# Final norm tail: order and grouping of the matmuls that form the mean-square columns of each token half

A Trainium2 kernel in raw Bass, reviewed for correctness before it was run.

## The reference

~~~python
import jax, jax.numpy as jnp
from jax import lax
import numpy as np
D_MODEL = 1024
BATCH = 1
SEQ = 512
DEPTH = 2
DEC_BATCH = 1
DEC_SEQ = 64
PAST_LEN = 128
CHUNK = 64
N_MIXERS = 2
N_POOL_LAYERS = (DEPTH + 1) // N_MIXERS
N_MLSTM_LAYERS = DEPTH // N_MIXERS
POOL_WINDOWS = (2, 4, 8, 16)
POOL_GROUPS = len(POOL_WINDOWS)
POOL_GROUP_WIDTH = D_MODEL // POOL_GROUPS
POOL_HIST = max(POOL_WINDOWS) - 1
MLSTM_HEADS = 4
MLSTM_DQK = D_MODEL // (2 * MLSTM_HEADS)
MLSTM_DV = D_MODEL // MLSTM_HEADS
MLSTM_QK = MLSTM_HEADS * MLSTM_DQK
MLSTM_V = MLSTM_HEADS * MLSTM_DV
MLSTM_IN = 2 * MLSTM_QK + 2 * MLSTM_V + 2 * MLSTM_HEADS
D_FF = 2816
EPS = 1e-6
kernel_name = 'pool_mlstm_macaron_stream_step'
def _rmsnorm(x, g):
    x32 = x.astype(jnp.float32)
    y = x32 * lax.rsqrt(jnp.mean(x32 * x32, axis=-1, keepdims=True) + EPS) * g.astype(jnp.float32)
    return y.astype(x.dtype)
def _swiglu(u, w_in, w_out):
    h = u @ w_in
    a, b = h[..., :D_FF], h[..., D_FF:]
    return (jax.nn.silu(a) * b) @ w_out
def _pool_mixer(u, hist, pos0, w_pool, b_pool, scale):
    B, S, _ = u.shape
    ext = jnp.concatenate([hist.astype(u.dtype), u], axis=1)
    ext32 = ext.astype(jnp.float32)
    csum = jnp.pad(jnp.cumsum(ext32, axis=1), ((0, 0), (1, 0), (0, 0)))
    pos = pos0 + jnp.arange(S)
    hi = csum[:, POOL_HIST + 1:POOL_HIST + 1 + S]
    means = []
    for g, w in enumerate(POOL_WINDOWS):
        c = slice(g * POOL_GROUP_WIDTH, (g + 1) * POOL_GROUP_WIDTH)
        lo = csum[:, POOL_HIST + 1 - w:POOL_HIST + 1 - w + S, c]
        cnt = jnp.minimum(pos + 1, w).astype(jnp.float32)
        means.append((hi[..., c] - lo) / cnt[None, :, None])
    d = jnp.concatenate(means, axis=-1) - ext32[:, POOL_HIST:]
    d = d.reshape(B, S, POOL_GROUPS, POOL_GROUP_WIDTH)
    y = jnp.einsum('bsgc,gce->bsge', d, w_pool.astype(jnp.float32)).reshape(B, S, D_MODEL)
    y = (y + b_pool.astype(jnp.float32)) * scale.astype(jnp.float32)
    return y.astype(u.dtype), ext[:, -POOL_HIST:]
def _mlstm_cell(q, k, v, log_i, log_f, C0, n0, m0):
    B, S, H, _ = q.shape
    L = min(CHUNK, S)
    NC = S // L
    def blocks(a):
        a = a.reshape((B, NC, L, H) + a.shape[3:])
        return jnp.moveaxis(a, (1, 3), (0, 2))
    causal = jnp.tril(jnp.ones((L, L), dtype=bool))
    def step(carry, xs):
        C, n, m = carry
        qc, kc, vc, ic, fc = xs
        b = jnp.cumsum(fc, axis=-1)
        log_d = jnp.where(causal, b[..., :, None] - b[..., None, :] + ic[..., None, :], -jnp.inf)
        log_state = b + m[..., None]
        m_t = jnp.maximum(jnp.max(log_d, axis=-1), log_state)
        w_intra = jnp.exp(log_d - m_t[..., None])
        w_state = jnp.exp(log_state - m_t)
        s = jnp.einsum('bhtd,bhsd->bhts', qc, kc) * w_intra
        num = jnp.einsum('bhts,bhsv->bhtv', s, vc) + w_state[..., None] * jnp.einsum('bhvd,bhtd->bhtv', C, qc)
        den = jnp.sum(s, axis=-1) + w_state * jnp.einsum('bhd,bhtd->bht', n, qc)
        h = num / jnp.maximum(jnp.abs(den), jnp.exp(-m_t))[..., None]
        m_new = m_t[..., -1]
        w_carry = jnp.exp(b[..., -1] + m - m_new)
        w_write = jnp.exp(b[..., -1:] - b + ic - m_new[..., None])
        C_new = w_carry[..., None, None] * C + jnp.einsum('bhsv,bhsd->bhvd', vc * w_write[..., None], kc)
        n_new = w_carry[..., None] * n + jnp.einsum('bhs,bhsd->bhd', w_write, kc)
        return (C_new, n_new, m_new), h
    init = (C0.astype(jnp.float32), n0.astype(jnp.float32), m0.astype(jnp.float32))
    xs = (blocks(q), blocks(k), blocks(v), blocks(log_i), blocks(log_f))
    (C, n, m), h = lax.scan(step, init, xs)
    h = jnp.moveaxis(h, (0, 2), (1, 3)).reshape(B, S, H, MLSTM_DV)
    return h, (C, n, m)
def _mlstm_mixer(u, C0, n0, m0, w_in, b_i, b_f, g_norm, w_out):
    B, S, _ = u.shape
    p = u @ w_in
    o0 = 2 * MLSTM_QK + MLSTM_V
    g0 = o0 + MLSTM_V
    q = p[..., :MLSTM_QK].astype(jnp.float32).reshape(B, S, MLSTM_HEADS, MLSTM_DQK) * (MLSTM_DQK ** -0.5)
    k = p[..., MLSTM_QK:2 * MLSTM_QK].astype(jnp.float32).reshape(B, S, MLSTM_HEADS, MLSTM_DQK)
    v = p[..., 2 * MLSTM_QK:o0].astype(jnp.float32).reshape(B, S, MLSTM_HEADS, MLSTM_DV)
    o = p[..., o0:g0].astype(jnp.float32)
    log_i = p[..., g0:g0 + MLSTM_HEADS].astype(jnp.float32) + b_i.astype(jnp.float32)
    log_f = jax.nn.log_sigmoid(p[..., g0 + MLSTM_HEADS:].astype(jnp.float32) + b_f.astype(jnp.float32))
    h, state = _mlstm_cell(q, k, v, log_i, log_f, C0, n0, m0)
    h = h * lax.rsqrt(jnp.mean(h * h, axis=-1, keepdims=True) + EPS)
    h = h.reshape(B, S, MLSTM_V) * g_norm.astype(jnp.float32)
    y = (jax.nn.sigmoid(o) * h).astype(u.dtype) @ w_out
    return y, state
def _trunk(x, pool_hist, mC, mn, mm, pos0, norm_ffn1, ffn1_w_in, ffn1_w_out, norm_mix, pool_w, pool_b,
           pool_scale, mlstm_w_in, mlstm_b_i, mlstm_b_f, mlstm_norm, mlstm_w_out, norm_ffn2, ffn2_w_in,
           ffn2_w_out, norm_final):
    pool_new, C_new, n_new, m_new = [], [], [], []
    for i in range(DEPTH):
        j = i // N_MIXERS
        x = x + 0.5 * _swiglu(_rmsnorm(x, norm_ffn1[i]), ffn1_w_in[i], ffn1_w_out[i])
        u = _rmsnorm(x, norm_mix[i])
        if i % N_MIXERS == 0:
            y, hist = _pool_mixer(u, pool_hist[j], pos0, pool_w[j], pool_b[j], pool_scale[j])
            pool_new.append(hist.astype(pool_hist.dtype))
        else:
            y, (C, n, m) = _mlstm_mixer(u, mC[j], mn[j], mm[j], mlstm_w_in[j], mlstm_b_i[j], mlstm_b_f[j],
                                        mlstm_norm[j], mlstm_w_out[j])
            C_new.append(C.astype(mC.dtype))
            n_new.append(n.astype(mn.dtype))
            m_new.append(m.astype(mm.dtype))
        x = x + y
        x = x + 0.5 * _swiglu(_rmsnorm(x, norm_ffn2[i]), ffn2_w_in[i], ffn2_w_out[i])
    return _rmsnorm(x, norm_final), jnp.stack(pool_new), jnp.stack(C_new), jnp.stack(n_new), jnp.stack(m_new)
def setup_inputs(seed: int = 0) -> dict:
    key = jax.random.key(seed)
    ks = jax.random.split(key, 24)
    f32 = jnp.float32
    def nrm(k, shape, scale):
        return jax.random.normal(k, shape, f32) * scale
    b_f = jnp.broadcast_to(jnp.linspace(3.0, 6.0, MLSTM_HEADS, dtype=f32), (N_MLSTM_LAYERS, MLSTM_HEADS))
    return {
        'x_prompt': nrm(ks[0], (BATCH, SEQ, D_MODEL), 1.0),
        'x_sample': nrm(ks[1], (DEC_BATCH, DEC_SEQ, D_MODEL), 1.0),
        'state_pool': nrm(ks[2], (N_POOL_LAYERS, DEC_BATCH, POOL_HIST, D_MODEL), 1.0),
        'state_mlstm_C': nrm(ks[3], (N_MLSTM_LAYERS, DEC_BATCH, MLSTM_HEADS, MLSTM_DV, MLSTM_DQK), 0.1),
        'state_mlstm_n': nrm(ks[4], (N_MLSTM_LAYERS, DEC_BATCH, MLSTM_HEADS, MLSTM_DQK), 0.1),
        'state_mlstm_m': nrm(ks[5], (N_MLSTM_LAYERS, DEC_BATCH, MLSTM_HEADS), 0.5),
        'norm_ffn1': 1.0 + nrm(ks[6], (DEPTH, D_MODEL), 0.05),
        'ffn1_w_in': nrm(ks[7], (DEPTH, D_MODEL, 2 * D_FF), D_MODEL ** -0.5),
        'ffn1_w_out': nrm(ks[8], (DEPTH, D_FF, D_MODEL), D_FF ** -0.5),
        'norm_mix': 1.0 + nrm(ks[9], (DEPTH, D_MODEL), 0.05),
        'pool_w': nrm(ks[10], (N_POOL_LAYERS, POOL_GROUPS, POOL_GROUP_WIDTH, POOL_GROUP_WIDTH), POOL_GROUP_WIDTH ** -0.5),
        'pool_b': nrm(ks[11], (N_POOL_LAYERS, D_MODEL), 0.02),
        'pool_scale': 1.0 + nrm(ks[12], (N_POOL_LAYERS, D_MODEL), 0.1),
        'mlstm_w_in': nrm(ks[13], (N_MLSTM_LAYERS, D_MODEL, MLSTM_IN), D_MODEL ** -0.5),
        'mlstm_b_i': nrm(ks[14], (N_MLSTM_LAYERS, MLSTM_HEADS), 0.1),
        'mlstm_b_f': b_f + nrm(ks[15], (N_MLSTM_LAYERS, MLSTM_HEADS), 0.1),
        'mlstm_norm': 1.0 + nrm(ks[16], (N_MLSTM_LAYERS, MLSTM_V), 0.05),
        'mlstm_w_out': nrm(ks[17], (N_MLSTM_LAYERS, MLSTM_V, D_MODEL), MLSTM_V ** -0.5),
        'norm_ffn2': 1.0 + nrm(ks[18], (DEPTH, D_MODEL), 0.05),
        'ffn2_w_in': nrm(ks[19], (DEPTH, D_MODEL, 2 * D_FF), D_MODEL ** -0.5),
        'ffn2_w_out': nrm(ks[20], (DEPTH, D_FF, D_MODEL), D_FF ** -0.5),
        'norm_final': 1.0 + nrm(ks[21], (D_MODEL,), 0.05),
    }
def reference(x_prompt, x_sample, state_pool, state_mlstm_C, state_mlstm_n, state_mlstm_m, norm_ffn1,
              ffn1_w_in, ffn1_w_out, norm_mix, pool_w, pool_b, pool_scale, mlstm_w_in, mlstm_b_i, mlstm_b_f,
              mlstm_norm, mlstm_w_out, norm_ffn2, ffn2_w_in, ffn2_w_out, norm_final):
    weights = (norm_ffn1, ffn1_w_in, ffn1_w_out, norm_mix, pool_w, pool_b, pool_scale, mlstm_w_in, mlstm_b_i,
               mlstm_b_f, mlstm_norm, mlstm_w_out, norm_ffn2, ffn2_w_in, ffn2_w_out, norm_final)
    B = x_prompt.shape[0]
    zero_pool = jnp.zeros((N_POOL_LAYERS, B, POOL_HIST, D_MODEL), state_pool.dtype)
    zero_C = jnp.zeros((N_MLSTM_LAYERS, B, MLSTM_HEADS, MLSTM_DV, MLSTM_DQK), state_mlstm_C.dtype)
    zero_n = jnp.zeros((N_MLSTM_LAYERS, B, MLSTM_HEADS, MLSTM_DQK), state_mlstm_n.dtype)
    zero_m = jnp.zeros((N_MLSTM_LAYERS, B, MLSTM_HEADS), state_mlstm_m.dtype)
    y_prompt, pool_p, C_p, n_p, m_p = _trunk(x_prompt, zero_pool, zero_C, zero_n, zero_m, 0, *weights)
    y_sample, pool_s, C_s, n_s, m_s = _trunk(x_sample, state_pool, state_mlstm_C, state_mlstm_n,
                                             state_mlstm_m, PAST_LEN, *weights)
    return (y_prompt, y_sample, pool_p, C_p, n_p, m_p, pool_s, C_s, n_s, m_s)
_drawn_inputs = setup_inputs
def setup_inputs(seed=0):
    import zlib
    import numpy as np
    out = dict(_drawn_inputs(seed))
    spreads = {}
    factors = {'state_mlstm_n': 8.0, 'state_mlstm_m': 8.0, 'mlstm_norm': 3.12}
    for name, (base, spread) in spreads.items():
        noise = np.random.default_rng([zlib.crc32(name.encode()), seed]).standard_normal(out[name].shape)
        drawn = base * np.exp(spread * noise) if base else spread * noise
        out[name] = __import__('jax').numpy.asarray(drawn.astype(out[name].dtype))
    for name, factor in factors.items():
        out[name] = (out[name] * factor).astype(out[name].dtype)
    return out
~~~

## The kernel before

This version passed the check below.

Parts that the change does not touch are left out, as marked.

~~~python
import concourse.bass as bass
from concourse import mybir
P = 128
D_MODEL = 1024
DT = D_MODEL // P
KP = DT // 2
SEQ, DEC_SEQ = 512, 64
TOK = SEQ + DEC_SEQ
HALF = TOK // 2
D_FF = 2816
FT = D_FF // P
PAIRS = FT // 2
HIST = 15
GROUPS = 4
U_STRIDE = (TOK + HIST + 15) // 16 * 16
IN, NEXT, START, LAST, BAND = 0, 128, 128 + HIST, 128 + 2 * HIST, 128 + 2 * HIST + DEC_SEQ
HEADS = 4
DV = 256
C_ROW = (HEADS * (DV + 1) * 4 + 31) // 32 * 32
CH = 128
NB = SEQ // CH + 1
EPS = 1e-6
N_PROJ = 3 * DT
ENTRY = 4 * P
RING = 8
OUT_UNIT = (6, 5)
PIECES = ("nB11", "T1", "nB21", "nB22", "nT3", "T2", "nT4")
MOVING = {"M1": "nB11", "M2": "nB21", "M3": "nB22", "M4": "nT4", "M5": "T1", "M6": "T2", "M7": "nT3"}
# ... lines 29 to 40 left out
COLD, WARM = product_orders()
def order_of(f, ph):
    return COLD if f < 2 and ph == 0 else WARM
ROOT_AT = (6, 6, 4, 4)
TURN_ROOT_AT = ((8, 9, 10, 11), (8, 9, 10, 11), (5, 6, 7, 8), (5, 6, 7, 8))
PARTS = ((0, 2), (2, 4), (4, 7))
# ... lines 47 to 99 left out
AT, KEYS, PLACE, LEAVES, RAW_AFTER, SLOT, TURN = unit_tables()
U_POOL, U_M, U_MOUT, U_END = AT["pool", 0], AT["gates",], AT["mout", 0], len(KEYS)
def encoder_step(nc, a):
    F32, F32R = mybir.dt.float32, mybir.dt.float32r
    ALU, ACT = mybir.AluOpType, mybir.ActivationFunctionType
# ... lines 105 to 135 left out
    tmp = sb("tmp", [P, 2, TOK], at=rows_at)
    sumsq, sq = sb("sumsq", [P, TOK], at=rows_at + 2 * TOK * 4), sb("sq", [P, TOK], at=rows_at + 3 * TOK * 4)
    side_at = region(7 * HALF * 4)
    side = sb("side", [P, 7, HALF], at=side_at)
# ... lines 140 to 152 left out
    pool_bs = sb("pool_bs", [P, DT])
    mean_w = sb("mean_w", [P, P])
    warm = sb("warm", [P, 1])
    rms_col = sb("rms_col", [P, 40])
# ... lines 157 to 201 left out
    ps = nc.alloc_psum_tensor("ps", [P, 8, 512], F32)
# ... lines 203 to 239 left out
    h_hi_ready, h_ready = sem("h_hi_ready"), sem("h_ready")
    sq_step, sumsq_ready = sem("sq_step"), sem("sumsq_ready")
    sq_last, sumsq_full, sq8_made = sem("sq_last"), sem("sumsq_full"), sem("sq8_made")
    hist_psum, hist_root, hist_rms = sem("hist_psum"), sem("hist_root"), sem("hist_rms")
# ... lines 244 to 257 left out
    N_POOL, N_MIX, N_FINAL = 1, 4, 6
    THIRD = HALF // 3
    SQ_FINAL = (2 * DT - 4) + 3 * (2 * DT - 2)
    GROUPS_OUT = (((0, 4), (4, 8)), ((0, 3), (3, 6), (6, 8)))
    SUM_TURN = {N_POOL: 1, 3: 2, N_MIX: 3, 5: 4, N_FINAL: 5}
    def even_stage(f, kp):
        if f is ffn_b and kp >= 2:
            return halves((xt if kp == 2 else sq)[:, :])
        return stage(f, kp)[:, 0:2, :]
    def stage(f, kp):
# ... lines 268 to 284 left out
    out_psum, out_read = sem("out_psum"), sem("out_read")
    act_order, squares = sem("act_order"), sem("squares")
    var_ready, root_done, scale_ready, h_scaled = (
        sem("var_ready"), sem("root_done"), sem("scale_ready"), sem("h_scaled"))
    og_ready, u_free = sem("og_ready"), sem("u_free")
    y_psum, y_read, y_hi, y_lo = sem("y_psum"), sem("y_read"), sem("y_hi"), sem("y_lo")
    out_ready, x_scaled = sem("out_ready"), sem("x_scaled")
    half_out, half_added, half_squared = sem("half_out"), sem("half_added"), sem("half_squared")
    half_mean, half_root, half_diag, half_spread = (
        sem("half_mean"), sem("half_root"), sem("half_diag"), sem("half_spread"))
    SAMPLE_COL = 39
# ... lines 296 to 306 left out
    AFTER_V = [[("cols", 0), ("mb", 0)], [("mb", 1), ("mb", 2)], [("mb", 3), ("vt", 0)],
               [("vt", 1), ("sk", 0)], [("vt", 2), ("sk", 1)], [("vt", 3), ("sk", 2)],
               [("vt", 4), ("vt", 5), ("sk", 3)], [("vt", 6), ("sk", 4)], [("vt", 7)]]
    ITEM_AT = [sum(map(len, AFTER_V[:t])) for t in range(10)]
    ALL_ITEMS = sum(AFTER_V, [])
# ... lines 312 to 314 left out
    IN_O = [(("vt", 7), ("upd", 0)), (("out", 0), ("upd", 1)), (("out", 1), ("upd", 2)),
            (("out", 2), ("upd", 3)), (("out", 3), ("upd", 4)), (("out", 4), None),
            (None, None), (None, None)]
    ROUNDS = [(0, 2, CH), (2, 4, CH), (4, 5, DEC_SEQ)]
    BEFORE_ROOT = [2, 4, 5]
# ... lines 320 to 322 left out
    with block as block:
        @block.sync
        def _(sp):
# ... lines 326 to 409 left out
            for h in range(2):
                at = slice(h * HALF, (h + 1) * HALF)
                for first, end in GROUPS_OUT[h]:
                    count += 1
# ... lines 414 to 417 left out
        def _(pool):
            pool.memset(mean_w[:, :], 1.0 / D_MODEL).then_inc(mean_made, 1)
            pool.dma_start(vecs[:, :, :], a["vecs"]).then_inc(consts_landed, 16)
            pool.dma_start(gate_b[:, :], a["gate_b"]).then_inc(consts_landed, 16)
# ... lines 422 to 430 left out
            steps = [0]
            def square(j, first, last, done=sumsq_ready):
                if first:
                    pool.tensor_tensor(sumsq[:, :], x[:, j, :], x[:, j, :], ALU.mult).then_inc(sq_step, 1)
                    steps[0] += 1
                    return
                pool.wait_ge(sq_step, steps[0])
                pool.tensor_tensor(sq[:, :], x[:, j, :], x[:, j, :], ALU.mult).then_inc(sq_step, 1)
                steps[0] += 1
                pool.wait_ge(sq_step, steps[0])
                add = pool.tensor_tensor(sumsq[:, :], sumsq[:, :], sq[:, :], ALU.add)
                if last:
                    add.then_inc(done, 1)
# ... lines 444 to 536 left out
        def _(act):
# ... lines 538 to 540 left out
            act.wait_ge(mean_made, 1)
            act.activation(warm[:, :], mean_w[:, 0:1], ACT.Copy)
            def hi(u):
                if SLOT[u] is not None:
# ... lines 545 to 619 left out
            def last_square(norm):
                act.activation(warm[:, :], eps_col[:, :], ACT.Sqrt)
                act.wait_ge(x_ready, DT * (norm + 1))
                act.wait_ge(sumsq_ready, SUM_TURN[norm])
                act.activation(sq[:, :], x[:, DT - 1, :], ACT.Square).then_inc(sq_last, 1)
            def root_cols(norm, n):
                act.wait_ge(norm_psum, norm + 1)
# ... lines 627 to 859 left out
            for j in range(DT):
# ... lines 861 to 863 left out
                elif middle:
                    c = middle[1]
                    _, L = block_cols(c)
                    act.wait_ge(out_read, c + 1)
                    for h in range(HEADS):
                        last = act.activation(junk[0:L, :], v_one[0:L, c, h, 0:DV], ACT.Square,
                                              accum_out=ssum[0:L, c, h:h + 1])
                        if h < HEADS - 1:
                            last.then_inc(act_order, 1)
                            order += 1
                            act.wait_ge(act_order, order)
                    last.then_inc(squares, 1)
                if j - 1 in BEFORE_ROOT:
                    r = BEFORE_ROOT.index(j - 1)
# ... lines 878 to 924 left out
            def scale_tile(j):
                act.wait_ge(sq_step, SQ_FINAL + max(1, 2 * j))
                act.activation(x[:, j, :], x[:, j, :], ACT.Copy, scale=gains[:, N_FINAL, j:j + 1]) \
                    .then_inc(x_scaled, 1)
            def square_half(h):
                at = slice(h * HALF, (h + 1) * HALF)
                act.wait_ge(half_added, h + 1)
                act.activation(sq[:, at], x[:, DT - 1, at], ACT.Square).then_inc(half_squared, 1)
            def root_half(h):
                act.wait_ge(half_mean, h + 1)
                act.activation(rms_col[0:THIRD, 3 * h:3 * h + 3], ps[0:THIRD, 2 * h, 0:3], ACT.Sqrt,
                               bias=eps_col[0:THIRD, :]).then_inc(half_root, 1)
            def scale_half(h):
                at = slice(h * HALF, (h + 1) * HALF)
                act.wait_ge(half_squared, h + 1)
                act.activation(x[:, DT - 1, at], x[:, DT - 1, at], ACT.Copy,
                               scale=gains[:, N_FINAL, DT - 1:DT]).then_inc(x_scaled, 1)
            for j in range(DT):
                ahead(ffn_d.unit(1, "out", j, 0))
# ... lines 944 to 947 left out
            act.activation(warm[:, :], eps_col[:, :], ACT.Sqrt)
            act.wait_ge(sumsq_ready, SUM_TURN[N_FINAL])
            square_half(0)
            scale_tile(DT - 2)
# ... lines 952 to 957 left out
        def _(dve):
# ... lines 959 to 1023 left out
            def add_last(norm):
                dve.wait_ge(sq_last, 1)
                dve.wait_ge(sumsq_ready, SUM_TURN[norm])
                dve.tensor_tensor(sumsq[:, :], sumsq[:, :], sq[:, :], ALU.add).then_inc(sumsq_full, 1)
            def rstd_of(norm):
                dve.wait_ge(norm_root, norm + 1)
                dve.reciprocal(rstd[:, :], rstd[:, :]).then_inc(rstd_ready, 1)
                dve.wait_ge(rstd_ready, norm + 1)
            def rstd_part(norm, q):
                dve.wait_ge(norm_root, norm + 1)
                at = slice(q * (TOK // 4), (q + 1) * (TOK // 4))
                part = dve.reciprocal(rstd[:, at], rstd[:, at])
                if q == 3:
# ... lines 1037 to 1324 left out
            def chunk(kind, c):
                _, L = block_cols(c)
# ... lines 1327 to 1345 left out
            def variance(r):
# ... lines 1347 to 1350 left out
                enm = cols[0:L, e0:e0 + 4 * (end - first)].rearrange("p (c h) -> p c h", h=HEADS)
                dve.wait_ge(squares, end)
                link(dve.scalar_tensor_tensor(d, den, -1.0, den, ALU.mult, ALU.max))
                link(dve.tensor_tensor(d, d, enm, ALU.max))
# ... lines 1355 to 1429 left out
            def add_half(h):
                at = slice(h * HALF, (h + 1) * HALF)
                dve.wait_ge(half_out, h + 1)
                dve.tensor_tensor(x[:, DT - 1, at], x[:, DT - 1, at], ps[:, out_bank(DT - 1) + h, 0:HALF], ALU.add) \
                    .then_inc(half_added, 1)
            def turn_half(h):
                col = rms_col[0:THIRD, 3 * h:3 * h + 3]
                dve.wait_ge(half_root, h + 1)
                link(dve.reciprocal(col, col))
                dve.scalar_tensor_tensor(tmp[0:THIRD, h, 0:HALF].rearrange("p (c t) -> p c t", c=3),
                                         ident[0:THIRD, 0:THIRD].unsqueeze(1).to_broadcast([THIRD, 3, THIRD]),
                                         float(D_MODEL), col.unsqueeze(2).to_broadcast([THIRD, 3, THIRD]),
                                         ALU.mult, ALU.mult).then_inc(half_diag, 1)
            def out_group(h, i):
# ... lines 1444 to 1466 left out
        def _(pe):
            def passes(u, kk, m_h, m_l):
                w = slice(PLACE[u] + kk * P, PLACE[u] + (kk + 1) * P)
                return (w_hi[:, w], m_h), (w_hi[:, w], m_l), (w_lo[:, w], m_h)
            def block_mm(u, kk, k, bank, first, last):
# ... lines 1472 to 1476 left out
            def product_mm(f, ph, prod, n, kp):
# ... lines 1478 to 1480 left out
                for p, (w, m) in enumerate(passes(u, kp, u7[:, kp, 0, piece, :], u7[:, kp, 1, piece, :])):
                    mm = pe.matmul(dst, w, m, start=prod in ("M1", "M2", "M5") and kp == 0 and p == 0,
                                   stop=kp == KP - 1 and p == 2,
                                   skip_group_check=prod in ("M3", "M4", "M6", "M7"))
                if kp == KP - 1:
                    mm.then_inc(unit_used, 1)
# ... lines 1487 to 1509 left out
            def norm(n):
                pe.wait_ge(sumsq_ready, SUM_TURN[n])
                for h in range(2):
                    mm = pe.matmul(ps[:, 6 + h, 0:HALF], mean_w[:, :], sumsq[:, h * HALF:(h + 1) * HALF],
                                   start=True, stop=True)
                mm.then_inc(norm_psum, 1)
            def norm_tiles(f, turns):
                for i in turns:
                    j = (0, 2, 4, 6, 1, 3, 5, 7)[i] if f is ffn_a else i
                    pe.wait_ge(sq8_made, DT * f.i + i + 1)
                    for h in range(2):
                        mm = pe.matmul(ps[:, 6 + h, 0:HALF], mean_w[:, :], sq8[:, j, h * HALF:(h + 1) * HALF],
                                       start=i == 0, stop=i == DT - 1, skip_group_check=True)
                    if i == DT - 1:
                        mm.then_inc(norm_psum, 1)
# ... lines 1525 to 1592 left out
            def norm_cols(n):
                pe.wait_ge(sumsq_full, 1)
                for c in range(NB):
                    c0, L = block_cols(c)
                    col = c if c < NB - 1 else SAMPLE_COL
                    mm = pe.matmul(ps[0:L, 6, col:col + 1], sumsq[:, c0:c0 + L], mean_w[:, 0:1],
                                   start=True, stop=True)
                mm.then_inc(norm_psum, 1)
            def norm_hist():
                for s, end in enumerate((SEQ, TOK)):
                    mm = pe.matmul(ps[:, 7, 300 + HIST * s:300 + HIST * (s + 1)], mean_w[:, :],
                                   sumsq[:, end - HIST:end], start=True, stop=True)
                mm.then_inc(hist_psum, 1)
            def project_two(n, bank, ready, base, ahead=None):
# ... lines 1607 to 1612 left out
                            pe.wait_ge(lo_split, n + s + 1)
                        mm = block_mm(n + s, k, u_tile(k), bank + 2 * s, k == 0, k == DT - 1)
                        if k == DT - 1:
                            mm.then_inc(unit_used, 1)
            pe.wait_ge(mean_made, 1)
            for _ in range(18):
                pe.matmul(ps[:, 7, 0:P], mean_w[:, :], mean_w[:, :], start=True, stop=True)
            pe.wait_ge(consts_made, 2)
            ffn(ffn_a)
            def pool_project(g):
                pe.wait_ge(lo_split, U_POOL + g + 1)
                pe.wait_ge(u_ready, 2 * g + 2)
                at = PLACE[U_POOL + g]
                w_h, w_l = (w[:, at:at + ENTRY] for w in (w_hi, w_lo))
                if g >= 2:
                    pe.wait_ge(z_dve, g - 1)
                    pe.wait_ge(z_act, g - 1)
                for c in range(NB):
                    if g >= 2 and c == NB - 1:
                        pe.wait_ge(z_act, 1 if g == 2 else 3)
                    c0, L = block_cols(c)
                    if c == NB - 1:
                        L += HIST
                    for k in range(2):
                        u_h, u_l = (u[:, 2 * g + k, c0:c0 + L] for u in (up_hi, up_lo))
                        for p, (u, w) in enumerate(((u_h, w_h), (u_h, w_l), (u_l, w_h))):
                            mm = pe.matmul(z_place(g, c, L), u, w[:, 2 * P * k:2 * P * (k + 1)],
                                           start=k == 0 and p == 0, stop=k == 1 and p == 2)
                mm.then_inc(unit_used, 1)
            def pool_windows(g):
                pe.wait_ge(z_dve, g + 1)
                pe.wait_ge(z_act, g + 1)
                for m in range(2):
                    j = 2 * g + m
                    if 0 < g < GROUPS - 1:
                        pe.wait_ge(x_ready, 2 * DT + j - 1)
                    zs = [z[:, g, c, m * P:(m + 1) * P] for c in range(NB - 1)]
                    pe.matmul(ps[:, window_bank(g) + m, 0:HIST], zs[0], bands[:, g, START:LAST], start=True, stop=True)
                    pe.matmul(ps[:, window_bank(g) + m, HIST:CH], zs[0], bands[:, g, IN + HIST:NEXT], start=True, stop=True)
                    for c in range(1, NB - 1):
                        pe.matmul(ps[:, window_bank(g) + m, c * CH:(c + 1) * CH], zs[c], bands[:, g, IN:NEXT],
                                  start=True, stop=False)
                        mm = pe.matmul(ps[:, window_bank(g) + m, c * CH:c * CH + HIST], zs[c - 1], bands[:, g, NEXT:START],
                                       start=False, stop=True)
                    mm.then_inc(pool_psum, 1)
                rows = DEC_SEQ + HIST
                if g == 0:
                    pe.wait_ge(z_act, 2)
                for m in range(2):
                    j = 2 * g + m
                    mm = pe.matmul(ps[:, sample_bank(g), j * DEC_SEQ:(j + 1) * DEC_SEQ],
                                   z[0:rows, g, NB - 1, m * P:(m + 1) * P], bands[0:rows, g, LAST:BAND],
                                   start=True, stop=True)
                mm.then_inc(pool_psum, 1)
            pe.wait_ge(hist_lo, 1)
            pool_project(0)
            norm_cols(N_POOL)
            norm_hist()
            pool_project(1)
            pe.wait_ge(bands_landed, 16)
            pool_windows(0)
            pool_project(2)
            pool_windows(1)
            pool_project(3)
            pool_windows(2)
            pool_windows(3)
            ffn(ffn_b)
            ffn(ffn_c)
            pe.wait_ge(lo_split, U_M + 1)
            pe.wait_ge(x_ready, 5 * DT - 1)
            for k in range(DT):
                pe.wait_ge(u_ready, DT + k + 1)
                for p, u in enumerate(u_tile(k)):
                    for h in range(2):
                        mm = pe.matmul(ps[:, 4 + h, 0:HALF], w_hi[:, PLACE[U_M] + k * P:PLACE[U_M] + (k + 1) * P],
                                       u[:, h * HALF:(h + 1) * HALF], start=k + p == 0,
                                       stop=k + p == DT)
            mm.then_inc(unit_used, 1)
            norm(N_MIX)
            pe.wait_ge(x_ready, 5 * DT)
            for g in range(1, 9):
                if g > 2:
                    pe.wait_ge(proj_read, g)
                project(U_M + g, 2 * (g % 2))
            def item(kind, n, k):
                b = 4 + 2 * (k % 2)
                if k >= 2:
                    pe.wait_ge(*taken(k - 2))
                if k == 1:
                    pe.wait_ge(norm_root, N_MIX + 1)
                if kind == "cols":
                    pe.wait_ge(enm_row, 1)
                    pe.wait_ge(sel_made, 3)
                    for c in range(NB):
                        c0, L = block_cols(c)
                        for r, rows in enumerate((r_a, r_e)):
                            o = 16 * r + 4 * c if c < NB - 1 else 36 + 4 * r
                            pe.matmul(ps[0:L, b, o:o + 4], rows[:, c0:c0 + L], ident[0:4, 0:4],
                                      start=True, stop=True)
                    for h in range(HEADS):
                        mm = pe.matmul(ps[:, b, 32 + h:33 + h], sel[:, h, :], m_first[:, :],
                                       start=True, stop=True)
                elif kind == "mb":
                    for h in range(2):
                        mm = pe.matmul(ps[:, b + h, 0:HALF], sel[:, n, :], r_m[:, h * HALF:(h + 1) * HALF],
                                       start=True, stop=True)
                elif kind == "vt":
                    pe.wait_ge(proj_read, 10 + n + 1)
                    for c in range(NB - 1):
                        pe.transpose(ps[:, b, c * CH:(c + 1) * CH], og[:, n, c * CH:(c + 1) * CH], ident[:, :])
                    mm = pe.matmul(ps[0:DEC_SEQ, b + 1, 0:P], og[:, n, SEQ:TOK], ident[:, :],
                                   start=True, stop=True)
                elif kind == "sk":
                    c0, L = block_cols(n)
                    for h in range(HEADS):
                        k_c = k_t[:, h, c0:c0 + L]
                        pe.matmul(ps[0:L, b, h * L:(h + 1) * L], k_c, q_t[:, h, c0:c0 + L],
                                  start=True, stop=True)
                        if L == P:
                            mm = pe.transpose(ps[:, b + 1, h * P:(h + 1) * P], k_c, ident[:, :])
                        else:
                            mm = pe.matmul(ps[0:L, b + 1, h * P:(h + 1) * P], k_c, ident[:, :],
                                           start=True, stop=True)
                mm.then_inc(core_psum, 1)
            def chunk(kind, c):
                c0, L = block_cols(c)
                old, _ = old_state(c)
                if kind == "upd":
                    if c == 0:
                        pe.wait_ge(*taken(ITEM_AT[9] - 2))
                        pe.wait_ge(*taken(ITEM_AT[9] - 1))
                    else:
                        pe.wait_ge(out_read, c)
                    for h in range(HEADS):
                        mm = pe.matmul(ps[:, 4 + h, 0:DV + 1], k_w[0:L, c, h, :], v_one[0:L, c, h, :],
                                       start=True, stop=True)
                    mm.then_inc(upd_psum, 1)
                else:
                    pe.wait_ge(state_ready, c + 1)
                    if c:
                        pe.wait_ge(q_scaled, c)
                    if c == NB - 1:
                        pe.wait_ge(state_landed, 16)
                    for h in range(HEADS):
                        mm = pe.matmul(ps[0:L, 4 + h, 0:DV + 1], probs[0:L, h, c0:c0 + L],
                                       v_one[0:L, c, h, :], start=True, stop=c == 0)
                        if c:
                            mm = pe.matmul(ps[0:L, 4 + h, 0:DV + 1], q_t[:, h, c0:c0 + L],
                                           c_st[old][:, h, :], start=False, stop=True)
                    mm.then_inc(out_psum, 1)
            for t in range(DT):
                pe.wait_ge(proj_read, 9 + t)
                project(U_M + 9 + t, 2 * ((9 + t) % 2))
                for k, (kind, n) in enumerate(AFTER_V[t], ITEM_AT[t]):
                    item(kind, n, k)
            def in_o(what):
                if what and what[0] == "vt":
                    item("vt", 7, ITEM_AT[8])
                elif what:
                    chunk(*what)
            def heads_back(j):
                b = 4 + 2 * (j % 2)
                h, d0 = j // 2, j % 2 * P
                if j >= 2:
                    pe.wait_ge(y_read, j - 1)
                for c in range(NB - 1):
                    pe.transpose(ps[:, b, c * CH:(c + 1) * CH], v_one[:, c, h, d0:d0 + P], ident[:, :])
                pe.matmul(ps[:, b + 1, 0:DEC_SEQ], v_one[0:DEC_SEQ, NB - 1, h, d0:d0 + P],
                          ident[0:DEC_SEQ, 0:DEC_SEQ], start=True, stop=True).then_inc(y_psum, 1)
            def first_heads():
                pe.wait_ge(h_scaled, NB)
                heads_back(0)
                heads_back(1)
            for j in range(DT):
                pe.wait_ge(proj_read, 17 + j)
                if j < DT - 1:
                    middle, behind = IN_O[j]
                    project(U_M + 17 + j, 2 * ((17 + j) % 2), middle=lambda: in_o(middle))
                    in_o(behind)
                else:
                    project(U_M + 17 + j, 2 * ((17 + j) % 2), middle=first_heads, middle_at=DT - 2)
            pe.wait_ge(proj_read, 26)
            project_two(U_MOUT, 0, y_lo, 0, ahead=lambda k: heads_back(k + 2) if k + 2 < DT else None)
            for j in range(2, DT):
                if j == 2:
                    pe.wait_ge(y_read, DT)
                elif j >= 4:
                    pe.wait_ge(x_ready, 5 * DT + j - 1)
                project(U_MOUT + j, out_bank(j), each=u_free if j == DT - 1 else None)
            def last_half(h, first, end):
                at = slice(h * HALF, (h + 1) * HALF)
                for k in range(first, end):
                    s, kk = (0, k) if k < OUT_UNIT[0] else (1, k - OUT_UNIT[0])
                    u = ffn_d.unit(1, "out", DT - 1, s)
                    for p, (w, m) in enumerate(passes(u, kk, h_hi[:, k, at], h_lo[:, k, at])):
                        mm = pe.matmul(ps[:, out_bank(DT - 1) + h, 0:HALF], w, m, start=k == 0 and p == 0,
                                       stop=k == PAIRS - 1 and p == 2, skip_group_check=True)
                if end == PAIRS:
                    mm.then_inc(half_out, 1)
            def half_cols(h):
                pe.wait_ge(sumsq_ready, SUM_TURN[N_FINAL])
                pe.wait_ge(half_squared, h + 1)
                for c in range(3):
                    at = slice(h * HALF + c * THIRD, h * HALF + (c + 1) * THIRD)
                    pe.matmul(ps[0:THIRD, 2 * h, c:c + 1], sumsq[:, at], mean_w[:, 0:1], start=True, stop=False)
                    mm = pe.matmul(ps[0:THIRD, 2 * h, c:c + 1], sq[:, at], mean_w[:, 0:1], start=False, stop=True)
                mm.then_inc(half_mean, 1)
            def spread_half(h):
                pe.wait_ge(half_diag, h + 1)
                pe.matmul(ps[:, 1 + 2 * h, 0:HALF], mean_w[0:THIRD, :], tmp[0:THIRD, h, 0:HALF],
                          start=True, stop=True).then_inc(half_spread, 1)
            ffn_in(ffn_d, 0)
            ffn_out(ffn_d, 0)
            ffn_in(ffn_d, 1)
            ffn_out(ffn_d, 1, DT - 1)
            pe.wait_ge(x_ready, 6 * DT + DT - 2)
            for s in range(2):
                pe.wait_ge(lo_split, ffn_d.unit(1, "out", DT - 1, s) + 1)
            last_half(0, 0, PAIRS)
            last_half(1, 0, 4)
            half_cols(0)
            last_half(1, 4, 7)
            spread_half(0)
            last_half(1, 7, PAIRS)
            half_cols(1)
            spread_half(1)
def _tiles(v):
    return v.reshape((DT, P) + v.shape[1:]).swapaxes(0, 1)
def _bands():
    import numpy as np
    bands = np.zeros((P, GROUPS, BAND), np.float32)
    for g in range(GROUPS):
        w = 2 << g
        s, t = np.arange(P)[:, None], np.arange(P)[None, :]
        inside = (s <= t) & (s > t - w)
        bands[:, g, IN:NEXT] = inside / w - (s == t)
        bands[:, g, NEXT:START] = (s > P + t[:, :HIST] - w) / w
        bands[:, g, START:LAST] = (inside / np.minimum(t + 1, w) - (s == t))[:, :HIST]
        bands[:DEC_SEQ, g, LAST:BAND] = bands[:DEC_SEQ, g, IN:IN + DEC_SEQ]
        past = np.arange(-HIST, 0)[:, None]
        bands[DEC_SEQ:DEC_SEQ + HIST, g, LAST:BAND] = (past > t[:, :DEC_SEQ] - w) / w
    return bands
def kernel(x_prompt, x_sample, state_pool, state_mlstm_C, state_mlstm_n, state_mlstm_m, norm_ffn1,
           ffn1_w_in, ffn1_w_out, norm_mix, pool_w, pool_b, pool_scale, mlstm_w_in, mlstm_b_i, mlstm_b_f,
           mlstm_norm, mlstm_w_out, norm_ffn2, ffn2_w_in, ffn2_w_out, norm_final):
    import numpy as np
    import concourse.bacc as bacc
    from concourse.bass_utils import run_bass_kernel_spmd
    def ffn_in(w):
        w = np.asarray(w).reshape(2, KP, 2, P, 2, FT, P).transpose(0, 5, 4, 2, 3, 1, 6)
        return w.reshape(2, FT, 4, P, ENTRY)
    def ffn_out(w):
        return np.asarray(w).reshape(2, FT, P, DT, P).transpose(0, 3, 2, 1, 4).reshape(2, DT, P, FT * P)
    def square_w(w, n):
        return np.asarray(w).reshape(DT, P, n, P).transpose(2, 1, 0, 3).reshape(n, P, DT * P)
    w_mix = np.asarray(mlstm_w_in)[0]
    f1, mx, f2 = np.asarray(norm_ffn1), np.asarray(norm_mix), np.asarray(norm_ffn2)
    gains = np.stack([f1[0], mx[0], f2[0], f1[1], mx[1], f2[1], np.asarray(norm_final)], 1)
    vecs = np.stack([np.asarray(v)[0] for v in (pool_b, pool_scale, mlstm_norm)], 1)
    ins = {
        "x": _tiles(np.concatenate([np.asarray(x_prompt)[0], np.asarray(x_sample)[0]]).T),
        "pool_hist": _tiles(np.asarray(state_pool)[0, 0].T),
        "bands": _bands(),
        "state_c": np.concatenate([np.asarray(state_mlstm_C)[0, 0].transpose(2, 0, 1),
                                   np.asarray(state_mlstm_n)[0, 0].T[:, :, None]], 2),
        "state_m": np.asarray(state_mlstm_m)[0, 0].reshape(HEADS, 1),
        "gains": _tiles(gains).transpose(0, 2, 1),
        "vecs": _tiles(vecs).transpose(0, 2, 1),
        "gate_b": np.stack([np.asarray(mlstm_b_i)[0], np.asarray(mlstm_b_f)[0]], 1),
        "ffn1_in": ffn_in(ffn1_w_in), "ffn1_out": ffn_out(ffn1_w_out),
        "ffn2_in": ffn_in(ffn2_w_in), "ffn2_out": ffn_out(ffn2_w_out),
        "pool_w": np.asarray(pool_w)[0].reshape(GROUPS, 2, P, 2 * P).transpose(0, 2, 1, 3).reshape(GROUPS, P, 4 * P),
        "mlstm_in": square_w(w_mix[:, :N_PROJ * P], N_PROJ),
        "mlstm_gates": _tiles(w_mix[:, N_PROJ * P:]).reshape(P, DT * 2 * HEADS),
        "mlstm_out": square_w(np.asarray(mlstm_w_out)[0], DT),
    }
    outs = {
        "y": (P, DT, TOK),
        "pool_prompt": (P, DT, HIST), "pool_sample": (P, DT, HIST),
        "c_prompt": (P, HEADS, DV + 1), "c_sample": (P, HEADS, DV + 1),
        "m_prompt": (HEADS, 1), "m_sample": (HEADS, 1),
    }
    nc = bacc.Bacc("TRN2", target_bir_lowering=False, num_devices=1)
    arrays, aps = {}, {}
    for name, v in ins.items():
        arrays["in_" + name] = np.ascontiguousarray(v)
        aps[name] = nc.dram_tensor("in_" + name, v.shape, mybir.dt.from_np(v.dtype), kind="ExternalInput").ap()
    for name, shape in outs.items():
        aps[name] = nc.dram_tensor("out_" + name, shape, mybir.dt.float32, kind="ExternalOutput").ap()
    encoder_step(nc, aps)
    got = run_bass_kernel_spmd(nc, [arrays], core_ids=[0]).results[0]
    r = {name: got["out_" + name] for name in outs}
    def rows(v):
        return np.ascontiguousarray(v.transpose(2, 1, 0).reshape(1, v.shape[2], D_MODEL))
    def state(v):
        return (np.ascontiguousarray(v[:, :, :DV].transpose(1, 2, 0))[None, None],
                np.ascontiguousarray(v[:, :, DV].T)[None, None])
    c_p, n_p = state(r["c_prompt"])
    c_s, n_s = state(r["c_sample"])
    return (rows(r["y"][:, :, :SEQ]), rows(r["y"][:, :, SEQ:]), rows(r["pool_prompt"])[None], c_p, n_p,
            r["m_prompt"].reshape(1, 1, HEADS), rows(r["pool_sample"])[None], c_s, n_s,
            r["m_sample"].reshape(1, 1, HEADS))
~~~

## The change

The last norm needs, per token half, a 96×3 block of mean squares: `sumsq` (tiles 0 to 6) plus `sq` (tile 7), each multiplied by a column of `mean_w`. The change issues the three `sumsq` matmuls as soon as `sumsq_ready` allows and waits for `half_squared` only before the three `sq` matmuls, so half of the work leaves the critical tail. The three columns are now open together in one PSUM bank, so only the first matmul carries `start`. The others overwrite or add according to the written bits.

~~~diff
--- before.py
+++ after.py
@@ -1809,14 +1809,17 @@
                                        stop=k == PAIRS - 1 and p == 2, skip_group_check=True)
                 if end == PAIRS:
                     mm.then_inc(half_out, 1)
             def half_cols(h):
-                pe.wait_ge(sumsq_ready, SUM_TURN[N_FINAL])
-                pe.wait_ge(half_squared, h + 1)
-                for c in range(3):
-                    at = slice(h * HALF + c * THIRD, h * HALF + (c + 1) * THIRD)
-                    pe.matmul(ps[0:THIRD, 2 * h, c:c + 1], sumsq[:, at], mean_w[:, 0:1], start=True, stop=False)
-                    mm = pe.matmul(ps[0:THIRD, 2 * h, c:c + 1], sq[:, at], mean_w[:, 0:1], start=False, stop=True)
+                for squares in (sumsq, sq):
+                    if squares is sumsq:
+                        pe.wait_ge(sumsq_ready, SUM_TURN[N_FINAL])
+                    else:
+                        pe.wait_ge(half_squared, h + 1)
+                    for c in range(3):
+                        at = slice(h * HALF + c * THIRD, h * HALF + (c + 1) * THIRD)
+                        mm = pe.matmul(ps[0:THIRD, 2 * h, c:c + 1], squares[:, at], mean_w[:, 0:1],
+                                       start=squares is sumsq and c == 0, stop=squares is sq, skip_group_check=True)
                 mm.then_inc(half_mean, 1)
             def spread_half(h):
                 pe.wait_ge(half_diag, h + 1)
                 pe.matmul(ps[:, 1 + 2 * h, 0:HALF], mean_w[0:THIRD, :], tmp[0:THIRD, h, 0:HALF],
~~~

## The check

The check is the build for the chip, then a run in the instruction-level simulator with its race detector on. The run must end, and the outputs must be finite and agree with the reference within bounds. The ways it can end:

A. it passes
B. a data race: two accesses to the same memory (SBUF, PSUM or DRAM) that nothing orders, a PSUM bank conflict among them
C. a semaphore race: a wait that different increments can meet, or an increment or clear that is not ordered with a wait and can change what the wait sees
D. deadlock or hang: instructions wait on each other for ever, whether the build finds the cycle, the simulator stops, or the run times out
E. NaN or inf turns up in an output or on the way
F. wrong values: finite, but they differ from the reference by more than the check allows
G. a read of memory that was never written or still holds another tile's data, or an access out of bounds
H. the build refuses the kernel: no space, an operand or instruction that the hardware rules do not allow, or a check of the builder such as low-precision accumulation
I. the chip stops the program with an error

## The review, before the run

**Accumulation bits: the riskiest point.** `THIRD` is 288/3 = 96, so each output is `ps[0:96, 2*h, c:c+1]` and covers exactly quadrants 0 to 2. The issue order is now sumsq c=0,1,2, then sq c=0,1,2.

- By the Trainium skill's PSUM page, a starting matmul clears the written bits of the whole 2 KiB bank over the quadrants it touches. Without a start, a matmul overwrites where the bit is clear and adds where it is set.
- `start=squares is sumsq and c == 0` fires once per call. It clears the bank, then writes column 0 and sets its bit.
- Columns 1 and 2 find clear bits, so they overwrite old FFN products and set their bits.
- The three `sq` matmuls find set bits and add. Each column ends as sumsq part plus sq part, as before.
- A start on each `c` would have dropped the sumsq part of columns 0 and 1. The code avoids that.
- No other matmul enters bank `2*h` between the two passes, because PE runs the function straight through.

**Earlier write into banks 0 and 2.** The sumsq matmuls no longer sit behind `half_squared`, so earlier readers of those banks must be ordered by something else. This deserves the least trust, because `out_bank` and the FFN input evacuation are not shown.

- Gate and up products left in banks 0 to 3 by `ffn_in(ffn_d, 1)` feed `h`. The output matmuls consume all eleven pairs of `h` before the tail, so those reads should be ordered before it.
- In the mixer output, tile 2 waits for `y_read` (banks 4 to 7), and tile j ≥ 4 waits for tiles up to j-2. That implies output banks alternating between 4 and 6, with tile 7 in 6 and 7.
- If tile 7 sat in banks 2 and 3 instead, `half_cols(1)` would write bank 2 after PE had passed `half_squared >= 1` in `half_cols(0)`. That wait follows `add_half(0)`, the reader of bank 2, so this is safe too.
- If tile 6 sat in bank 0, `sumsq_ready` at 5 follows Pool's square of tile 6, which needs that tile's add.
- Bank 0 or 1 for tile 7 is excluded: `spread_half(0)` writes bank 1 while `last_half(1, ...)` is still open.

**Concurrent bank use.** While PE writes bank 0, DVE reads tile 7's half in another bank. While PE writes bank 2, ACT may read bank 0 and DVE may read bank 1. No bank is shared.

**SBUF operands.** `sumsq` is read after `sumsq_ready >= 5`, as before. ACT writes `sq[:, at]` in `square_half`, and PE reads it after `half_squared >= h + 1`; only the sq pass reads it. `tmp` occupies the first 2*TOK floats at `rows_at` and `sumsq` starts after them, so `turn_half` overwrites neither sum.

**Counts and hang.** `half_mean` still gets one increment per call, from the last `sq` matmul. PE completes in order, so `root_half` sees all six results. `half_squared` 1 needs `half_out` 1, issued by the complete `last_half(0, 0, PAIRS)`; `half_squared` 2 needs `half_out` 2, issued before `half_cols(1)`. `sumsq_ready` needs only tiles 0 to 6. No cycle.

**Build.** Shapes and dtypes are unchanged. The loop variable `squares` hides the semaphore of that name only inside `half_cols`, which does not use that semaphore. The `is` tests compare the same two tensor objects that are in the tuple.

**Numerics.** The same two terms are added per column in the same order.

Chances: A 0.89, B 0.04, C 0.005, D 0.01, E 0.005, F 0.03, G 0.005, H 0.01, I 0.005.
Forecast: A

## The result

The version passed the check. It also gave the right result on a Trainium2 chip.

## An earlier try

An earlier version of this change gave wrong values:

~~~text
output 0 (1, 512, 1024): relative error 1.557e+00 (under 2e-2 is asked for); farthest at (0, 463, 646): 14.219505310058594 for 4.528987884521484
output 1 (1, 64, 1024): relative error 3.750e-06 (under 2e-2 is asked for); farthest at (0, 36, 1021): 0.1068626344203949 for 0.1068848967552185
output 2 (1, 1, 15, 1024): relative error 2.992e-06 (under 2e-2 is asked for); farthest at (0, 0, 12, 926): -3.6781609058380127 for -3.6781859397888184
output 3 (1, 1, 4, 256, 128): relative error 3.975e-06 (under 2e-2 is asked for); farthest at (0, 0, 3, 47, 51): -5.459905624389648 for -5.459969520568848
output 4 (1, 1, 4, 128): relative error 3.518e-06 (under 2e-2 is asked for); farthest at (0, 0, 3, 76): 7.718167304992676 for 7.718136310577393
output 5 (1, 1, 4): relative error 2.599e-06 (under 2e-2 is asked for); farthest at (0, 0, 1): 1.4482393264770508 for 1.448231816291809
output 6 (1, 1, 15, 1024): relative error 1.554e-06 (under 2e-2 is asked for); farthest at (0, 0, 6, 275): -1.8496750593185425 for -1.8496618270874023
output 7 (1, 1, 4, 256, 128): relative error 3.425e-06 (under 2e-2 is asked for); farthest at (0, 0, 0, 53, 50): 5.934664249420166 for 5.934697151184082
[cut]
~~~

From that version to this one:

~~~diff
--- before.py
+++ after.py
@@ -1812,19 +1812,19 @@
             def half_cols(h):
                 for squares in (sumsq, sq):
                     if squares is sumsq:
                         pe.wait_ge(sumsq_ready, SUM_TURN[N_FINAL])
                     else:
                         pe.wait_ge(half_squared, h + 1)
                     for c in range(3):
                         at = slice(h * HALF + c * THIRD, h * HALF + (c + 1) * THIRD)
                         mm = pe.matmul(ps[0:THIRD, 2 * h, c:c + 1], squares[:, at], mean_w[:, 0:1],
-                                       start=squares is sumsq, stop=squares is sq, skip_group_check=True)
+                                       start=squares is sumsq and c == 0, stop=squares is sq, skip_group_check=True)
                 mm.then_inc(half_mean, 1)
             def spread_half(h):
                 pe.wait_ge(half_diag, h + 1)
                 pe.matmul(ps[:, 1 + 2 * h, 0:HALF], mean_w[0:THIRD, :], tmp[0:THIRD, h, 0:HALF],
                           start=True, stop=True).then_inc(half_spread, 1)
             ffn_in(ffn_d, 0)
             ffn_out(ffn_d, 0)
             ffn_in(ffn_d, 1)
             ffn_out(ffn_d, 1, DT - 1)
~~~

## Why

**Written bits in bank `2*h`.** Three columns are open together in one PSUM bank, and only the first matmul of the call starts:

`start=squares is sumsq and c == 0, stop=squares is sq, skip_group_check=True`

`THIRD` is 96, so all six outputs cover partitions 0 to 95, the same three quadrants. By the Trainium skill's PSUM page, a starting matmul clears the bits, not the data, of the whole bank on its quadrants. A matmul without start overwrites where the bit is clear and adds where it is set. The six trips then give:

- sumsq, c=0: the bits are cleared, column 0 is written and its bit set.
- sumsq, c=1 and c=2: the bits are clear, so old contents are overwritten and the bits set.
- sq, c=0, 1, 2: the bits are set, so tile 7's part is added.

**The earlier try decides this.** It had `start=squares is sumsq`, so each of the three sumsq matmuls cleared the bank's bits. Only column 2 still had its bit when the `sq` pass began. Columns 0 and 1 were overwritten with tile 7's squares alone, and the sum of tiles 0 to 6 was lost.

The printed errors fit that account:

- The sample tokens sit at 512 to 575, which is offset 224 to 287 in half 1. Column 2 covers offsets 192 to 287, and output 1 was right to 3.750e-06.
- The farthest element of output 0 is at token 463, offset 175 in half 1, which is column 1.
- There the result is 14.22 against 4.53, a factor of 3.14. If tile 7 holds about one eighth of the squares, the root of 8 predicts about 2.83.
- Columns 0 and 1 cover 384 of the 512 prompt tokens. With a factor of 2.83, a norm-wise error would be 1.83 × √0.75 ≈ 1.58, against 1.557 printed.

The one added term `c == 0` turned that result into a pass. The states printed before the cut were right in both versions, since they do not depend on the final norm.

**The moved wait.** The `sumsq` pass needs only the wait on `sumsq_ready` for its operand. The `sq` pass still comes after `pe.wait_ge(half_squared, h + 1)`, and ACT raises that from the instruction that writes `sq[:, at]`. Dropping that wait would leave the read of `sq` without this order; that was not run.

**Counts.** `mm.then_inc(half_mean, 1)` stays outside both loops, so each call adds one, from the last `sq` matmul. Matmuls complete in program order, so `root_half` sees all three finished columns. An increment inside the pass loop would have let `root_half` read partial sums; that was not run.

**Earlier readers of banks 0 and 2.** `half_cols(1)` follows `spread_half(0)`, which waits for `half_diag`. That lies behind `root_half(0)` and `half_mean`, so PE has already passed `half_squared >= 1`. For both banks, the readers of the last FFN products are partly in lines left out. The pass with the race detector on shows that this run met no conflict; it does not show which wait gives the order.

**Not settled.** No run shows the effect on speed. What the check would say of the interleaved columns without `skip_group_check=True` was not run either.

## On a chip

A simulator pass leaves open whether the chip's written bits follow the simulated ones. The Trainium skill's PSUM page gives them as one per quadrant and column on trn2, and by the code all three columns cover the same whole quadrants. The result states that this version was also right on a Trainium2 chip; how many runs that rests on is not shown.

## The review in hindsight

The forecast was right. The step that decided it was following the bits through six matmuls, together with the sentence "A start on each `c` would have dropped the sumsq part of columns 0 and 1." That is the fault of the earlier try, down to the columns it spoiled.

One remark under concurrent bank use is loose: "While PE writes bank 2, ACT may read bank 0". In PE's order `spread_half(0)` stands before `half_cols(1)` and waits for `half_diag`, which DVE raises only after `half_root`, the end of ACT's read of bank 0. That overlap cannot occur. The conclusion that no bank is shared is unaffected.

## What to carry to other kernels

When a loop over accumulation groups is turned inside out, so that several columns of one PSUM bank are open at once, follow the written bits matmul by matmul. Only the first matmul in that bank and its quadrants may start, and check that it covers every quadrant the others write; a start on each column makes later additions to all but the column started last overwrite, and a disabled group check raises no objection. When such a fault gives wrong values, map the good and bad tokens back to columns: the column started last comes out right.
